# A change to a kernel

A Trainium2 kernel in Tile for eight cores. Each change is traced through the code before it is run; then its result is given, and at the end why.

## The inputs

From the reference program:

~~~python
D_MODEL = 1024
BATCH = 1
SEQ = 512
DEPTH = 2
CHUNK = 64
EPS = 1e-6
N_A_LAYERS = DEPTH // 2
N_B_LAYERS = DEPTH - N_A_LAYERS
SSM_EXPAND = 2
D_INNER = SSM_EXPAND * D_MODEL
SSM_HEAD_DIM = 64
N_SSM_HEADS = D_INNER // SSM_HEAD_DIM
N_SSM_GROUPS = 8
HEADS_PER_GROUP = N_SSM_HEADS // N_SSM_GROUPS
D_STATE = 128
SSM_CONV = 4
D_CONV_CH = D_INNER + 2 * N_SSM_GROUPS * D_STATE
D_IN_PROJ = D_INNER + D_CONV_CH + N_SSM_HEADS
ATT_HEAD_DIM = 64
N_Q_HEADS = D_MODEL // ATT_HEAD_DIM
N_KV_HEADS = 4
Q_PER_KV = N_Q_HEADS // N_KV_HEADS
Q_DIM = N_Q_HEADS * ATT_HEAD_DIM
KV_DIM = N_KV_HEADS * ATT_HEAD_DIM
WINDOW = 128
WINDOW_CHUNKS = WINDOW // CHUNK
D_FF = 2816
FFN_CONV = 3
kernel_name = "yoco_mamba2_swa_sink_convffn"
~~~

The reference program's inputs, by name, type and shape, before any split over the cores:

~~~text
x: bfloat16 [1, 512, 1024]
a_norm_pre: bfloat16 [1, 1024]
a_in_proj: bfloat16 [1, 1024, 6176]
a_conv_w: bfloat16 [1, 4, 4096]
a_conv_b: bfloat16 [1, 4096]
a_dt_bias: bfloat16 [1, 32]
a_a_log: bfloat16 [1, 32]
a_d_skip: bfloat16 [1, 32]
a_gate_norm: bfloat16 [1, 2048]
a_out_proj: bfloat16 [1, 2048, 1024]
a_norm_post: bfloat16 [1, 1024]
kv_norm: bfloat16 [1024]
w_kv: bfloat16 [1024, 512]
b_kv: bfloat16 [512]
b_norm_pre: bfloat16 [1, 1024]
w_q: bfloat16 [1, 1024, 1024]
b_q: bfloat16 [1, 1024]
sinks: bfloat16 [1, 16]
w_o: bfloat16 [1, 1024, 1024]
b_o: bfloat16 [1, 1024]
b_norm_post: bfloat16 [1, 1024]
f_norm_pre: bfloat16 [2, 1024]
f_up: bfloat16 [2, 1024, 5632]
f_conv_w: bfloat16 [2, 3, 5632]
f_conv_b: bfloat16 [2, 5632]
f_down: bfloat16 [2, 2816, 1024]
f_norm_post: bfloat16 [2, 1024]
~~~

## The kernel

This version passes the check below. Parts that the changes do not touch are left out, as marked.

~~~python
from concourse import mybir
import concourse.bass as bass
AX = ("core_a", "core_b", "hbm")
ACT = mybir.ActivationFunctionType
ALU = mybir.AluOpType
BF = mybir.dt.bfloat16
F32 = mybir.dt.float32
LN2 = 0.6931471805599453
def input_shard_spec():
    return {
        "a_out_proj": (None, AX, None),
        "f_down": (None, AX, None),
        "w_q": (None, None, AX),
        "b_q": (None, AX),
        "w_o": (None, AX, None),
        "sinks": (None, AX),
        "a_dt_bias": (None, AX),
        "a_a_log": (None, AX),
        "a_d_skip": (None, AX),
        "a_gate_norm": (None, AX),
    }
class Tl:
    def __init__(self, make, shape, dt, tag, bufs, psum):
        self.make, self.shape, self.dt, self.tag, self.bufs, self.psum = make, list(shape), dt, tag, bufs, psum
        self.real, self.hist, self.ops, self.no, self.bank = None, [], [], 0, None
    def get(self):
        if self.real is None:
            self.real = self.make()
        return self.real
    def __getitem__(self, idx):
        return Vw(self, [], [(0, n) for n in self.shape])[idx]
class Vw:
    def __init__(self, tile, chain, reg):
        self.tile, self.chain, self.reg = tile, chain, reg
    def _n(self, m, *a, **k):
        return Vw(self.tile, self.chain + [(m, a, k)], self.reg)
# ... lines 37 to 49 left out
    def rearrange(self, *a, **k):
        return self._n("rearrange", *a, **k)
    def unsqueeze(self, *a):
        return self._n("unsqueeze", *a)
    def to_broadcast(self, *a):
        return self._n("to_broadcast", *a)
    def mat(self):
        x = self.tile.get()
        for m, a, k in self.chain:
            x = getattr(x, m)(*a, **k)
        return x
    def free(self):
        n = 1
        for lo, hi in self.reg[1:]:
            n *= hi - lo
        return n
    def inner(self):
        return len(self.chain) > 1 and self.chain[-1][0] == "to_broadcast" and self.chain[-2][1] == (2,)
    def small(self):
        return self.tile.dt == BF and not self.tile.psum
def hit(a, b):
    return all(x[0] < y[1] and y[0] < x[1] for x, y in zip(a, b))
def covers(a, b):
    return all(x[0] <= y[0] and y[1] <= x[1] for x, y in zip(a, b))
class Op:
    __slots__ = ("alts", "deps", "i", "start", "end", "inst", "first", "need", "eng", "after", "lat", "nd", "succ", "bank", "ord", "pr")
class Sched:
    def __init__(self, real):
        self.real, self.ops, self.rot, self.late = real, [], {}, 0
    def tile(self, t):
        if t.tag is not None:
            ring = self.rot.setdefault(t.tag, [])
            t.no = len(ring)
            ring.append(t)
    def add(self, alts, writes, reads, after=(), lat=0):
        o = Op()
        o.pr = len(self.ops) + self.late
        o.alts, o.i, o.after, o.lat, o.inst = alts, len(self.ops), list(after), lat, None
        o.first, o.need, o.succ, o.bank, o.ord = [], [], [], None, []
        deps = {d: 1 for d in o.after}
        for v, w in [(r, False) for r in reads] + [(x, True) for x in writes]:
            t = v.tile
            if not t.ops and t.tag is not None:
                o.first.append(t)
            elif t.tag is not None and t.ops[0] is not o:
                o.ord.append(t.ops[0])
            t.ops.append(o)
            vreg = [(0, n) for n in t.shape] if t.psum else v.reg
            for reg, d, dw in t.hist:
                if (dw or w) and d is not o and hit(reg, vreg):
                    deps[d] = 1
            if w:
                t.hist = [h for h in t.hist if not covers(vreg, h[0]) or h[1] is o]
            t.hist.append((vreg, o, w))
        o.deps = list(deps)
        self.ops.append(o)
        return o
    def gap(self, d, o, e):
        if d.eng == e:
            return 0 if e == "pe" else (120 if e != "sp" else 0)
        if d.eng == "pe" or e == "pe":
            return 200
        return 130
    def run(self):
        ops = self.ops
        firsts = {}
        for t_ops in ops:
            for t in t_ops.first:
                ring = self.rot[t.tag]
                if t.no > 0:
                    p = ring[t.no - 1].ops
                    if p and p[0] is not t_ops:
                        t_ops.ord.append(p[0])
                if t.no >= t.bufs:
                    t_ops.need.extend(x for x in ring[t.no - t.bufs].ops if x is not t_ops)
        for o in ops:
            al = {d: 1 for d in o.deps}
            al.update({d: 1 for d in o.need + o.ord})
            o.nd = len(al)
            for d in al:
                d.succ.append(o)
        free = {"pe": 0, "act": 0, "dve": 0, "pool": 0, "sp": 0, "dma": 0}
        cand = [o for o in ops if o.nd == 0]
        for o in ops:
            o.eng = None
        order, opened, queue = [], set(), []
        while cand:
            best = None
            for o in cand:
                if o.bank and o.bank[1] and o.bank[0] in opened:
                    continue
                ch = None
                for e, c, f in o.alts:
                    r = free[e]
                    for d in o.deps:
                        r = max(r, d.end + self.gap(d, o, e))
                    for d in o.need:
                        r = max(r, d.end + self.gap(d, o, e))
                    for d in o.ord:
                        r = max(r, d.start)
                    if e == "sp" and len(queue) >= 8:
                        r = max(r, queue[-8])
                    if ch is None or r + c < ch[0] + ch[2]:
                        ch = (r, e, c, f)
                k = (ch[0], o.pr)
                if best is None or k < best[0]:
                    best = (k, o, ch)
            _, o, (r, e, c, f) = best
            if o.bank:
                (opened.discard if o.bank[2] else opened.add)(o.bank[0])
            o.eng, o.start = e, r
            free[e] = r + c
            o.end = r + c
            if o.lat:
                s = max(free["dma"], r + c + (700 if e == "pool" else 1500))
                free["dma"] = s + o.lat
                o.end = s + o.lat + 700
                if e == "sp":
                    queue.append(o.end)
            order.append((o, f))
            cand.remove(o)
            for x in o.succ:
                x.nd -= 1
                if x.nd == 0:
                    cand.append(x)
        if len(order) != len(ops):
            raise RuntimeError("the operations wait for each other")
        return order
def mat(x):
    if isinstance(x, Vw):
        return x.mat()
    return x
class Eng:
    def __init__(self, S, name):
        self._S, self._name = S, name
    def __getattr__(self, m):
        def call(*a, **k):
            o = self._S.add([self._alt(m, a, k)], *self._rw(m, a, k))
            if self._name == "pe" and a[0].tile.tag != "ps_y":
                t = a[0].tile
                tr = m == "transpose"
                o.bank = (t.bank or id(t), tr or k["start"], tr or k["stop"])
        return call
    def _rw(self, m, a, k):
        w, r = [], []
        for i, x in enumerate(a):
            if isinstance(x, Vw):
                (w if i == 0 else r).append(x)
        for n, x in k.items():
            if isinstance(x, Vw):
                (w if n in ("out", "accum_out") else r).append(x)
        if m == "matmul" and not k.get("start"):
            r.append(a[0])
        return w, r
    def _alt(self, m, a, k):
# ... lines 205 to 217 left out
        elif e == "dve":
# ... lines 219 to 221 left out
            elif m == "tensor_reduce":
                c = 70 + 1.04 * r[0].free()
            elif m == "reciprocal":
                c = 70 + 6.3 * n
            else:
                c = 70 + (0.52 if allbf else 1.04) * n
                if m == "tensor_scalar":
                    c += 55
        else:
            c = 90 + (0.95 if m in ("tensor_copy", "memset") else 2.1) * n
        real = self._S.real[e]
        def emit():
            return getattr(real, m)(*[mat(x) for x in a], **{q: mat(x) for q, x in k.items()})
        return e, c, emit
def kernel(tc, ins, outs):
# ... lines 237 to 239 left out
    NB = 2
    TB = 512 // NB
    OW = TB // 8
    NCH = TB // 128
    NQC = TB // 64
    GROUP = [list(range(8))]
    W3 = (128, 128, 96)
    SC = 2.0 ** -64
    EPS = 1e-6
    S = Sched({"pe": nc.tensor, "act": nc.scalar, "dve": nc.vector, "pool": nc.gpsimd, "sp": nc.sync})
    vec, act, pe, pool_e = Eng(S, "dve"), Eng(S, "act"), Eng(S, "pe"), Eng(S, "pool")
    ENG = {"dve": vec, "act": act, "pool": pool_e}
    def either(m, *a, engs=("dve", "pool"), **k):
        S.add([ENG[e]._alt(m, a, k) for e in engs], *vec._rw(m, a, k))
    def cp(o, i, engs=("act", "dve")):
        alts = [ENG[e]._alt("activation", (o, i, ACT.Copy), {}) if e == "act" else ENG[e]._alt("tensor_copy", (o, i), {})
                for e in engs]
        S.add(alts, [o], [i])
    es = ExitStack()
    with es:
        pp = es.enter_context(tc.sbuf_pool(name="pers", bufs=1))
        wk = es.enter_context(tc.sbuf_pool(name="work", bufs=2))
        ps = es.enter_context(tc.psum_pool(name="ps", bufs=1))
        def T(name, shape, dt=BF):
            t = Tl(None, shape, dt, None, 1, False)
            t.real = pp.tile(list(shape), dt, name=name)
            return t
        def Wt(tag, shape, dt=BF, bufs=2):
            t = Tl(lambda: wk.tile(list(shape), dt, name=tag, tag=tag, bufs=bufs), shape, dt, tag, bufs, False)
            S.tile(t)
            return t
        def P(tag, shape, dt=F32):
            tag = {"pj": "aux", "nrm": "aux", "cp": "ch", "cr": "ch"}.get(tag, tag)
            bufs = {"mm": 3, "aux": 3, "y": 1, "ch": 1}[tag]
            t = Tl(lambda: ps.tile(list(shape), dt, name=tag, tag=tag, bufs=bufs), shape, dt, "ps_" + tag, bufs, True)
            S.tile(t)
            return t
        nc.scalar.preload_act_table_set("natural_log_exp_and_others")
        pid = nc.sync.partition_id()
        kvh = pid // 2
        def ld(dst, src, after=(), eng="sp"):
            shp = 1
            for lo, hi in dst.reg:
                shp *= hi - lo
            holder = []
            def emit():
                inst = S.real[eng].dma_start(out=dst.mat(), in_=src)
                for g in after:
                    tc.add_manual_dep(inst.ins, g.inst.ins.name, mybir.DependencyInfo(
                        mybir.DependencyClass.Sync, mybir.DependencyReason.DATA), reason="keep the DMA queues free")
                return inst
            return S.add([(eng, 360 if eng == "sp" else 100, emit)], [dst], [], after=after, lat=shp * 2 / 340 + 20)
        xtp = [Wt("sb", [128, 2, 1024]) for _ in range(2)]
        prm = T("prm", [128, 128])
# ... lines 294 to 299 left out
        def ldin(off, width, dst):
            ld(win[:, :, dst:dst + width], ip[:, bass.ds(pid * width + off, width)].rearrange("(k p) c -> p k c", p=128))
# ... lines 302 to 345 left out
        ag = [[T(f"ag{s}_{b}", [128, 2, 8, 4, OW]) for b in range(NB)] for s in range(2)] * 2
        rs = [[T(f"rs{s}_{b}", [128, 2, 8, 4 * OW]) for b in range(NB)] for s in range(2)] * 2
        fin = rs[2]
        a0 = [T(f"a0_{b}", [128, 8, TB]) for b in range(NB)]
        g0 = T("g0", [128, 8], F32)
        pt = P("aux", [128, 128], BF)
        pe.transpose(pt[:, 0:8], prm[0:8, :], ident[0:8, 0:8])
        vec.tensor_copy(g0[:], pt[:, 0:8])
        def xnorm(i):
            x = xtp[i // 2][:, i % 2, :]
            junk = Wt("junk", [128, 1024], bufs=2)
            ss = T(f"xss{i}", [128, 1], F32)
            a1 = (junk[:], x, ACT.Square), dict(accum_out=ss[:])
            a2 = (junk[:], x, 1.0, x), dict(op0=ALU.mult, op1=ALU.mult, accum_out=ss[:])
            S.add([act._alt("activation", *a1), vec._alt("scalar_tensor_tensor", *a2)], *act._rw("activation", *a1))
            act.activation(ss[:], ss[:], ACT.Ln, scale=1.0 / 1024, bias=epsc[:])
            act.activation(ss[:], ss[:], ACT.Exp, scale=-0.5)
            vec.tensor_scalar(x, x, ss[:], None, op0=ALU.mult)
            p = P("aux", [128, 8, 128], BF)
            for k in range(8):
                pe.transpose(p[:, k, :], xtp[i // 2][:, i % 2, k * 128:(k + 1) * 128], ident[:])
            o = slice((i % 2) * 128, (i % 2) * 128 + 128)
            vec.tensor_tensor(a0[i // 2][:, 0:4, o], p[:, 0:4, :], g0[:, 0:4].unsqueeze(2).to_broadcast([128, 4, 128]),
                              op=ALU.mult)
            for k in range(4, 8):
                act.activation(a0[i // 2][:, k, o], p[:, k, :], ACT.Copy, scale=g0[:, k:k + 1])
# ... lines 372 to 398 left out
        for i in (0, 1):
            vec.tensor_scalar(diagD[:, i, :], ident[:], dcol[:, i:i + 1], None, op0=ALU.mult)
        allb = [t.real[:] for grp in (ag[:2], rs[:2]) for l in grp for t in l]
        cc = es.enter_context(tc.collective(replica_groups=GROUP, shared_outs=allb, sems=15 * NB))
        sem_i = [0]
        def xchg(dst, src, lat, **k):
            s = cc.sems[sem_i[0]]
            sem_i[0] += 1
            def emit():
                d = dst.mat()
                n = cc.remote_dma_broadcast_einops(d, src.mat(), remote_sem=s, **k)
                cc.wait_inc(s, n, acquire=[d])
            last = [d for _, d, w in src.tile.hist if w][-1]
            S.add([("pool", 150, emit)], [dst], [src], lat=lat)
            return last
        def bcast(dst, src, h):
            return xchg(dst[:, h, :, :, :], src[:, h * 4:h * 4 + 4, :], 728, repeat="R p k t -> S p R k t")
        def a2a(dst, src, h):
            return xchg(dst[:, h, :, :], src[:, h, :, :, :].rearrange("p s k t -> p (s k t)"), 728,
                        rearrange="R p (S f) -> S p R f")
        def sigmoid(v, w, tag="th"):
            e = Wt(tag + "e", [128, TB], F32, 4)
            act.activation(e[0:w, :], v, ACT.Exp, scale=-1.0)
            act.activation(e[0:w, :], e[0:w, :], ACT.Ln, scale=2.0 ** -64, bias=l64[0:w, 0:1])
            act.activation(e[0:w, :], e[0:w, :], ACT.Exp, scale=-1.0)
            return e
        hres = [[T(f"h{i}_{b}", [128, 8, OW], F32) for b in range(NB)] for i in range(2)]
        prmT = T("prmT", [128, 128], F32)
        def gain(r):
            return prmT[:, r:r + 8]
        def rstd(src, tag, p):
            sq = Wt("sq", [128, 8, OW])
            act.activation(sq[:], src, ACT.Square)
            p = p[:, 8, :]
            for k in range(8):
                pe.matmul(p, lhsT=onesk[:], rhs=sq[:, k, :], start=(k == 0), stop=(k == 7))
            r = Wt("r" + tag, [128, OW], F32)
            act.activation(r[:], p, ACT.Ln, bias=epsc[:])
            act.activation(r[:], r[:], ACT.Exp, scale=-0.5)
            return r
        def norm_send(b, h, g, dst):
            hw = h
            if g is not None:
                hw = Wt("hw", [128, 8, OW], F32, 1)
                vec.tensor_tensor(hw[:], h[:], gain(g).unsqueeze(2).to_broadcast([128, 8, OW]), op=ALU.mult)
            r = rstd(h[:], "n", P("cp", [128, 9, OW]))
            hn = Wt("hn", [128, 8, OW])
            for x in (0, 1):
                kx = slice(x * 4, x * 4 + 4)
                vec.tensor_tensor(hn[:, kx, :], hw[:, kx, :], r[:].unsqueeze(1).to_broadcast([128, 4, OW]), op=ALU.mult)
                bcast(dst, hn, x)
        def reduce_residual(b, recv, hin, hout, g, bias):
            pt = P("cp", [128, 9, OW])
            p = pt[:, 0:8, :]
            for x in (0, 1):
                px = pt[:, x * 4:x * 4 + 4, :]
                for R in range(8):
                    pe.matmul(px, lhsT=ident[:], rhs=recv[:, x, R, :].rearrange("p (k t) -> p k t", k=4),
                              start=(R == 0), stop=(R == 7 and not bias))
                if bias:
                    pe.matmul(px, lhsT=ident[:], rhs=bo_b[:, x * 4:x * 4 + 4, :], start=False, stop=True)
            r = rstd(p, "m", pt)
            mw = Wt("mw", [128, 8, OW], F32)
            vec.tensor_tensor(mw[:], p, gain(g).unsqueeze(2).to_broadcast([128, 8, OW]), op=ALU.mult)
            vec.tensor_tensor(mw[:], mw[:], r[:].unsqueeze(1).to_broadcast([128, 8, OW]), op=ALU.mult)
            vec.tensor_tensor(hout, hin[:], mw[:], op=ALU.add)
        def proj_out(b, s, lhs):
            sb = Wt("sb", [128, 2, 8, 4, OW], BF, 2)
            for kk in range(4):
                p = P("pj", [128, 2, TB])
                for i, (w, x) in enumerate(lhs):
                    for j in (0, 1):
                        pe.matmul(p[:, j, :], lhsT=w(kk * 2 + j), rhs=x, start=(i == 0 and j == 0),
                                  stop=(i == len(lhs) - 1 and j == 1), skip_group_check=True)
                o = (kk % 2) * 2
                cp(sb[:, kk // 2, :, o:o + 2, :].rearrange("p s k t -> p k s t"),
                   p[:].rearrange("p k (s t) -> p k s t", s=8))
                if kk % 2 == 1:
                    last = a2a(rs[s][b], sb, kk // 2)
            return last
        def big(p, w, c0, cw_, mv):
            for k in range(8):
                pe.matmul(p, lhsT=w[:, k, c0:c0 + cw_], rhs=mv[k], start=(k == 0), stop=(k == 7))
        def agmv(a):
            return [a[:, k // 4, :, k % 4, :] for k in range(8)]
        prevU = [None] * 4
        H = [T(f"H{i}", [128, 4, 64], F32) for i in range(2)]
        st = {"Hb": None, "hidx": 0}
        dtl, xz = {}, {}
        def mam_in(b):
            mv = [a0[b][:, k, :] for k in range(8)]
            xbc = []
            def xtile(i):
                p = P("mm", [128, TB])
                big(p[:], win, 256 + i * 128, 128, mv)
                U = Wt(f"U{i}", [128, TB + 3])
                if b == 0:
                    pool_e.memset(U[:, 0:3], 0.0)
                else:
                    cp(U[:, 0:3], prevU[i][:, TB:TB + 3], ("act", "dve", "pool"))
                prevU[i] = U
                cp(U[:, 3:TB + 3], p[:])
                pv = P("mm", [128, TB])
                pe.matmul(pv[:], lhsT=cbr[:, i * 128:(i + 1) * 128], rhs=one256[:], start=True, stop=False)
                for j in range(4):
                    pe.matmul(pv[:], lhsT=dg[:, i, j, :], rhs=U[:, j:j + TB], start=False, stop=(j == 3))
                th = sigmoid(pv[:], 128)
                o = Wt(f"xbc{i}", [128, TB])
                vec.scalar_tensor_tensor(o[:], pv[:], SC, th[:], op0=ALU.mult, op1=ALU.mult)
                xbc.append(o)
            xtile(0)
            xtile(1)
# ... lines 511 to 519 left out
            def b4(x):
                return x.unsqueeze(1).to_broadcast([128, NCH, 4])
# ... lines 522 to 524 left out
            act.activation(e[:], e[:], ACT.Ln, bias=1.0)
            vec.scalar_tensor_tensor(dt[:], v[:], 0.0, e[:], op0=ALU.max, op1=ALU.add)
            vec.scalar_tensor_tensor(dA[:], dt[:], -1.0, b4(abc[:]), op0=ALU.mult, op1=ALU.mult)
            dhl = T(f"dhl{b}", [128, 2, NCH, 4])
            vec.tensor_copy(dhl[:, 0, :, :], dA[:])
            vec.tensor_tensor(dhl[:, 1, :, :], dA[:], dhl[:, 0, :, :], op=ALU.subtract)
            pc = P("nrm", [128, NCH, 8])
            pe.matmul(pc[:, :, 0:4], lhsT=tri32[:], rhs=dA[:], start=True, stop=True, skip_group_check=True)
            pe.matmul(pc[:, :, 4:8], lhsT=ones32[:], rhs=dA[:], start=True, stop=True, skip_group_check=True)
            cs = T(f"cs{b}", [128, NCH, 8], F32)
            vec.tensor_copy(cs[:], pc[:])
# ... lines 536 to 543 left out
            for i in range(2):
                p = P("mm", [128, TB])
                big(p[:], win, i * 128, 128, mv)
                th = sigmoid(p[:], 128)
                z = Wt(f"zs{i}", [128, TB], F32)
                vec.scalar_tensor_tensor(z[:], th[:], SC, p[:], op0=ALU.mult, op1=ALU.mult)
                zs.append(z)
            xz[b] = (xbc, zs)
        def mam_ssd(b):
            xbc, zs = xz[b]
            Bt, Ct = xbc[2], xbc[3]
            dt, dhl, cs, dec = dtl[b]
            ly = P("y", [128, 2, TB])
            for i in range(2):
                pe.matmul(ly[:, i, :], lhsT=diagD[:, i, :], rhs=xbc[i][:], start=(i == 0), stop=False, skip_group_check=True)
            for c in range(NCH):
                cs_ = slice(c * 128, (c + 1) * 128)
                bcp = P("aux", [128, 4, 128])
                for j in range(4):
                    for hl in (0, 1):
                        pe.matmul(bcp[:, j, :], lhsT=dhl[:, hl, c, j:j + 1].to_broadcast([128, 128]), rhs=tri[:],
                                  start=(hl == 0), stop=(hl == 1))
                seg = Wt("seg", [128, 4, 128], F32)
                for j in range(4):
                    vec.tensor_scalar(seg[:, j, :], bcp[:, j, :], cs[:, c, j:j + 1], 0.0, op0=ALU.subtract, op1=ALU.min)
                E = Wt("E", [128, 4, 128])
                act.activation(E[:], seg[:], ACT.Exp)
                first = b == 0 and c == 0
                if not first:
                    eB = Wt("eB", [128, 4, 128], bufs=1)
                    act.activation(eB[:], bcp[:], ACT.Exp)
                pc = P("nrm", [128, 128])
                pe.matmul(pc[:], lhsT=Bt[:, cs_], rhs=Ct[:, cs_], start=True, stop=True, skip_group_check=True)
                tp = P("aux", [128, 384], BF)
                for i in range(3):
# ... lines 579 to 605 left out
                M = Wt("M", [128, 4, 128])
                vec.tensor_tensor(M[:], E[:], cbm[:].unsqueeze(1).to_broadcast([128, 4, 128]), op=ALU.mult)
                if not first:
                    CE = Wt("CE", [128, 4, 128], bufs=1)
# ... lines 610 to 638 left out
        def ldrow(r, src, n):
            ld(prm[r:r + n, :], src)
# ... lines 641 to 658 left out
        for l in (0, 1):
            fup.append(T(f"fup{l}", [128, 8, 704]))
            fdn.append(T(f"fdn{l}", [128, 3, 1024]))
        def ld_fup(l, g, kh, after=()):
            ld(fup[l][:, kh * 4:kh * 4 + 4, g * 352:g * 352 + 352],
               ins["f_up"][l, kh * 512:kh * 512 + 512, bass.ds(pid * 352 + g * 2816, 352)].rearrange("(k p) c -> p k c", p=128),
               after)
        def ld_fdn(l, after=()):
            ld(fdn[l][:, 0:2, :], ins["f_down"][l, 0:256, :].rearrange("(k p) c -> p k c", p=128), after)
            ld(fdn[l][0:96, 2, :], ins["f_down"][l, 256:352, :], after)
        for g in (0, 1):
            for kh in (0, 1):
# ... lines 671 to 678 left out
            ld(wkv0[:, :, g, :], ins["w_kv"][:, bass.ds(kvh * 64 + g * 256, 64)].rearrange("(k p) c -> p k c", p=128))
        wq = T("wq", [128, 8, 128])
        ld(wq[:], ins["w_q"][0].rearrange("(k p) c -> p k c", p=128))
        wo = T("wo", [128, 1024])
        ld(wo[:], ins["w_o"][0])
        def late_params():
            pt = P("aux", [128, 128], BF)
            pe.transpose(pt[:], prm[:], ident[:])
            vec.tensor_copy(prmT[:], pt[:])
            px = P("aux", [128, 8, NB * OW], BF)
            for k in range(8):
                pe.transpose(px[:, k, :], xs[:, k * 128:(k + 1) * 128], ident[0:NB * OW, 0:NB * OW])
            for b in range(NB):
                cp(hres[0][b][:], px[:, :, b * OW:(b + 1) * OW])
        late_params()
        fcT = [T(f"fcT{l}", [128, 6, 4], F32) for l in (0, 1)]
        def ffn_params():
            for l in (0, 1):
                pt = P("aux", [128, 6, 4], BF)
                for g in (0, 1):
                    for i, w in enumerate(W3):
                        o = g * 352 + i * 128
                        pe.transpose(pt[0:w, g * 3 + i, :], fcv[:, l, o:o + w], ident[0:4, 0:4])
                for g in (0, 1):
                    vec.tensor_copy(fcT[l][:, g * 3:g * 3 + 2, :], pt[:, g * 3:g * 3 + 2, :])
                    vec.tensor_copy(fcT[l][0:96, g * 3 + 2, :], pt[0:96, g * 3 + 2, :])
# ... lines 705 to 708 left out
        mam_ssd(0)
        reduce_residual(0, rs[0][0], hres[0][0], hres[1][0][:], 8, False)
        norm_send(0, hres[1][0], 16, ag[1][0])
        ffn_params()
        mam_in(1)
        mam_ssd(1)
        reduce_residual(1, rs[0][1], hres[0][1], hres[1][1][:], 8, False)
        norm_send(1, hres[1][1], 16, ag[1][1])
        bo_b = T("bo_b", [128, 8, OW])
        wk_d = T("wk_d", [128, 8, 128])
        wv_d = T("wv_d", [128, 8, 128])
        gb = T("gb", [128, 16])
        bq8 = T("bq8", [128, 1], F32)
        def attn_weights():
            pool_e.tensor_copy(bo_b[:], prmT[:, 72:80].unsqueeze(2).to_broadcast([128, 8, OW]))
            vec.tensor_copy(gb[:], prmT[:, 48:64])
            vec.tensor_scalar(bq8[:], prmT[:, 82:83], 0.125, None, op0=ALU.mult)
            for k in range(0, 8, 2):
                either("tensor_tensor", wq[:, k:k + 2, :], wq[:, k:k + 2, :],
                       gb[:, k:k + 2].unsqueeze(2).to_broadcast([128, 2, 128]), op=ALU.mult)
                for g, dst in ((0, wk_d), (1, wv_d)):
                    for d in (0, 1):
                        either("tensor_tensor", dst[:, k:k + 2, d * 64:d * 64 + 64], wkv0[:, k:k + 2, g, :],
                               gb[:, 8 + k:10 + k].unsqueeze(2).to_broadcast([128, 2, 64]), op=ALU.mult)
        fprev = {}
        def ffn(l, b, s, a):
            lhs = []
            mv = agmv(a)
            f = fcT[l]
            for i, w in enumerate(W3):
                vals = []
                for g in (0, 1):
                    p = P("mm", [128, TB])
                    big(p[0:w, :], fup[l], g * 352 + i * 128, w, mv)
                    t = g * 3 + i
                    U = Wt(f"fU{t}", [128, TB + 2])
                    if b == 0:
                        pool_e.memset(U[:, 0:2], 0.0)
                    else:
                        cp(U[0:w, 0:2], fprev[(l, t)][0:w, TB:TB + 2], ("act", "dve", "pool"))
                    fprev[(l, t)] = U
                    cp(U[0:w, 2:TB + 2], p[0:w, :], ("act",))
                    cv = Wt(f"fcv{g}", [128, TB], F32)
                    a1 = (cv[0:w, :], U[0:w, 0:TB], ACT.Identity), dict(bias=f[0:w, t, 3:4], scale=f[0:w, t, 0:1])
                    a2 = (cv[0:w, :], U[0:w, 0:TB], f[0:w, t, 0:1], f[0:w, t, 3:4]), dict(op0=ALU.mult, op1=ALU.add)
                    S.add([act._alt("activation", *a1), pool_e._alt("tensor_scalar", *a2)], *act._rw("activation", *a1))
                    vec.scalar_tensor_tensor(cv[0:w, :], U[0:w, 1:TB + 1], f[0:w, t, 1:2], cv[0:w, :], op0=ALU.mult,
                                             op1=ALU.add)
                    o = cv if g == 0 else Wt("fval", [128, TB])
                    vec.scalar_tensor_tensor(o[0:w, :], p[0:w, :], f[0:w, t, 2:3], cv[0:w, :], op0=ALU.mult, op1=ALU.add)
                    vals.append(o)
                th = sigmoid(vals[0][0:w, :], w)
                sg = Wt("sg", [128, TB])
                vec.scalar_tensor_tensor(sg[0:w, :], th[0:w, :], SC, vals[0][0:w, :], op0=ALU.mult, op1=ALU.mult)
                gt = Wt(f"gt{i}", [128, TB])
                either("tensor_tensor", gt[0:w, :], sg[0:w, :], vals[1][0:w, :], op=ALU.mult)
                lhs.append((lambda m, i=i, w=w: fdn[l][0:w, i, m * 128:(m + 1) * 128], gt[0:w, :]))
            return proj_out(b, s, lhs)
        ffn(0, 0, 1, ag[1][0])
        reduce_residual(0, rs[1][0], hres[1][0], hres[0][0][:], 32, False)
        norm_send(0, hres[0][0], None, ag[2][0])
        ffn(0, 1, 1, ag[1][1])
        S.late = 500
        attn_weights()
        S.late = 0
        reduce_residual(1, rs[1][1], hres[1][1], hres[0][1][:], 32, False)
        norm_send(1, hres[0][1], None, ag[2][1])
        KT = T("KT", [128, 512])
        NT = 4
        V = [T(f"V{i}", [128, 128]) for i in range(NT)]
        Vx = [T(f"Vx{i}", [128, 128]) for i in range(NT)]
# ... lines 780 to 783 left out
        for b in range(NB):
# ... lines 785 to 795 left out
            big(p[:], wv_d, 0, 128, mv)
            vT = Wt("vT", [128, TB], bufs=1)
            act.activation(vT[:], p[:], ACT.Identity, bias=prmT[:, 84:85])
            sc = P("aux", [128, NQC, 128])
# ... lines 800 to 839 left out
            for q in range(NQC):
                c = b * NQC + q
                v = V[c // 2] if c % 2 == 1 else Vx[c // 2]
                pe.matmul(op[:, q, :, :], lhsT=v[:], rhs=pT[:, q, :], start=True, stop=True, skip_group_check=True)
            oT = Wt("oT", [128, NQC, 64])
            for h in (0, 1):
                sl = slice(64 * h, 64 * h + 64)
                cp(oT[sl, :, :], op[sl, :, h, :])
            proj_out(b, 2, [(lambda m: wo[:, m * 128:(m + 1) * 128], oT[:].rearrange("p c q -> p (c q)"))])
            reduce_residual(b, rs[2][b], hres[0][b], hres[1][b][:], 64, True)
            norm_send(b, hres[1][b], 24, ag[3][b])
        def store(dst, src):
            S.add([("sp", 360, lambda: nc.sync.dma_start(out=dst, in_=src.mat()))], [], [src], lat=200)
        for b in range(NB):
            ffn(1, b, 3, ag[3][b])
            hf = Wt("hf", [128, 8, OW])
            reduce_residual(b, rs[3][b], hres[1][b], hf[:], 40, False)
            po = P("aux", [128, 256], BF)
            for k in range(8):
# ... lines 859 to 862 left out
            vec.tensor_copy(ot[:], po[:])
            fv = fin[b][:].rearrange("p h r f -> p (h r f)").rearrange("p (r f) -> p r f", r=8)
            xchg(fv, ot[:], 1456, repeat="R p f -> S p R f")
            for q in range(4):
                store(out[0, b * TB:(b + 1) * TB, q * 256:(q + 1) * 256].rearrange("(R t) c -> t R c", t=OW),
                      fin[b][q * OW:(q + 1) * OW].rearrange("p h r f -> p (h r f)").rearrange("p (r f) -> p r f", r=8))
        order = S.run()
        E = mybir.EngineType
        with tc.manual_schedule(engines={E.PE, E.Activation, E.DVE, E.Pool, E.SP}):
            last_y = max(j for j, (o, _) in enumerate(order) if any(t.tag == "ps_y" and o in t.ops for t in S.rot["ps_y"]))
            warm, pe_end = None, 0
            for j, (o, f) in enumerate(order):
                if o.eng == "pe":
                    if j > last_y and o.start - pe_end > 600:
                        if warm is None:
                            warm = ps.tile([128, 256], F32, name="warm", tag="y", bufs=1)
                        for _ in range(min(24, int((o.start - pe_end - 200) / 220))):
                            nc.tensor.matmul(warm[:], lhsT=ident.real[:], rhs=wo.real[:, 0:256], start=True, stop=True)
                    pe_end = o.end
                o.inst = f()
~~~

## The check

Each version is built for the chip and then run in the instruction-level simulator with its race detector on. The run must end, and the outputs must be finite and agree with the reference within bounds. A version can fail by a data race, a semaphore race, a deadlock, NaN or inf, wrong values, a read of memory that it has not written, or a refusal by the build. The simulator fills memory that was never written with NaN and refuses most reads of bytes that still belong to an earlier tile. Tile gives a tile its slot at its first write; tiles of one tag take their slots in the order in which the code first writes them, while other ready work may be reordered; a deadlock over slots is found when the kernel is built. The race detector takes semaphore waits and drains, with what follows from them, as order. Queue order serves between TensorE's matmuls and transposes, except in the row-tile case below; on another engine it does not order a compute instruction's write after an earlier compute instruction's read, whatever the distance. It also counts as data races, when nothing orders them, two engines on one PSUM bank and 32-partition quadrant, reads included; two matmuls from different row tiles of one tiling mode into one bank and quadrant; and two Pool instructions in which different Q7 cores both read or both write the same 16 partitions, the cores being counted from each operand's start partition. A wait on an engine's compute instruction covers its earlier compute instructions. Most reads of SBUF or PSUM bytes last written under another tensor's name are refused, padding included.

## Change 1, to the kernel above

~~~diff
--- before.py
+++ after.py
@@ -5,6 +5,29 @@
 ALU = mybir.AluOpType
 BF = mybir.dt.bfloat16
 F32 = mybir.dt.float32
+LATE = [
+    -70, 0, -680, 60, -573, -536, 64, -86, 7, 134, 144, 227, 240, 147, 144, 147, 153, 153, 33, 153, 267, 147, 157, 144,
+    -453, 147, -123, 187, -259, -16, 218, -566, -857, -557, -557, 37, -603, -606, -563, -603, -566, -896, -516, -1466,
+    -566, -1169, -869, -1216, -1430, -1577, -2147, -1857, -2184, -1434, -651, -564, 27, 13, -14, 7, 10, 7, -3, -3, -127,
+    -143, -157, 16, -284, 10, -137, -381, -375, -388, -84, -4, 16, 100, 90, 133, 133, 97, 67, -3, 0, 0, -3, 0, 0, 10,
+    10, 10, 10, 10, -440, -440, -440, -450, -1050, -1050, -1050, -453, -303, -561, -1771, -993, -833, -843, -996, -393,
+    207, -610, -430, -913, 0, 654, 44, -286, -239, -53, -63, 250, 730, 440, 527, 190, 220, 200, -310, 170, 20, 103, -10,
+    0, -30, -20, -10, -7, -37, 113, 0, 0, -377, -57, -37, -120, -417, -40, -260, -43, -20, -170, -170, 20, 60, 253, 53,
+    20, 13, 46, -37, -114, 0, -10, -1444, -10, -10, -160, -10, -13, 23, 20, -10, 14, 11, -282, 21, 381, 244, 1441, -496,
+    -7, 0, 10, 10, 90, 10, -190, 331, 341, -519, -479, -1116, 90, 10, 10, 10, 10, 90, -439, -172, -472, -169, -519,
+    -122, 340, 237, 840, 180, -870, 343, 343, 343, -47, 363, 13, 13, 569, 753, 423, 226, -227, 386, 33, 486, 426, 123,
+    123, 403, -187, 446, 926, 936, 256, 14, -96, -1179, -269, -710, -213, 230, -283, 100, 294, 291, -307, -297, -297,
+    -387, -124, 16, 234, 0, 0, 0, 0, 0, 0, 0, 0, 0, 0, 0, 3, 3, 3, 3, 3, 3, 3, 3, 3, -6, -6, -7, 910, 613, 1150, 283,
+    583, 880, 886, 1186, 880, 883, 1450, 1193, 2123, 2413, 567, 567, 744, 744, 1393, 700, -13, -200, -110, -90, 110, 37,
+    -920, -1100, -1144, -908, -881, -233, -1401, -738, -18, -471, -351, -804, -154, 1257, 427, 1100, 473, 833, 1330,
+    1316, 1506, 2343, 1623, 887, 2087, 1323, -600, 310, 130, 177, 414, -383, -1363, -407, 30, 30, 30, 30, 30, 30, 30,
+    30, 30, 30, 30, 30, 30, 30, 30, 30, 30, 0, 0, 0, -374, -1281, -497, -611, -597, -1117, -1117, -1117, -527, -527,
+    -1127, -1127, -2110, -2870, -2030, -550, 0, 0, -130, -100, -110, 70, -667, -700, -710, -520, -430, -663, 73, -480,
+    33, 930, 790, 350, 197, -103, -450, 750, 527, 104, -700, 394, 131, 588, 1, 531, 291, 608, 608, 210, 80, -640, -543,
+    -307, -307, -550, -930, -463, -600, -570, 50, 20, -63, 40, -44, -44, -47, -47, -10, -30, -57, -21, 116, 119, 116,
+    36, 46, 59, 56, 356, 56, 56, -94, 56, 56, -24, -27, -27, -44, -44, 69, 66, 66, 66, 66, 6, 326, 486, 789, 636, 486,
+    -124, 476, -724, -757, -947, -677, -677, -540, -570, -570, 30, 30, 0, -147, 0, 10, 20,
+]
 LN2 = 0.6931471805599453
 def input_shard_spec():
     return {
@@ -72,18 +95,20 @@
 def covers(a, b):
     return all(x[0] <= y[0] and y[1] <= x[1] for x, y in zip(a, b))
 class Op:
-    __slots__ = ("alts", "deps", "i", "start", "end", "inst", "first", "need", "eng", "after", "lat", "nd", "succ", "bank", "ord", "pr")
+    __slots__ = ("alts", "deps", "i", "start", "end", "inst", "first", "need", "eng", "after", "lat", "nd", "succ", "bank", "ord", "seg", "pr")
 class Sched:
-    def __init__(self, real):
-        self.real, self.ops, self.rot, self.late = real, [], {}, 0
+    def __init__(self, real, late):
+        self.real, self.ops, self.rot, self.late, self.n = real, [], {}, late, 0
     def tile(self, t):
         if t.tag is not None:
             ring = self.rot.setdefault(t.tag, [])
             t.no = len(ring)
             ring.append(t)
+    def seg(self):
+        self.n += 1
     def add(self, alts, writes, reads, after=(), lat=0):
         o = Op()
-        o.pr = len(self.ops) + self.late
+        o.seg = self.n
         o.alts, o.i, o.after, o.lat, o.inst = alts, len(self.ops), list(after), lat, None
         o.first, o.need, o.succ, o.bank, o.ord = [], [], [], None, []
         deps = {d: 1 for d in o.after}
@@ -110,51 +135,90 @@
         if d.eng == "pe" or e == "pe":
             return 200
         return 130
+    def prepare(self):
+        ops, clo = self.ops, {}
+        for o in ops:
+            m = 0
+            for d in o.deps:
+                m |= clo[d.i] | (1 << d.i)
+            clo[o.i] = m
+            for d in {d: 1 for d in o.deps + o.ord}:
+                d.succ.append(o)
+        self.pre = {}
+        for ring in self.rot.values():
+            for t in ring:
+                m = 0
+                for x in t.ops:
+                    m |= clo[x.i]
+                self.pre[t] = [u for u in ring if u is not t and m >> u.ops[0].i & 1]
+                if t.no and t.tag.startswith(("U", "fU", "Hb")):
+                    self.pre[t].append(ring[t.no - 1])
+                t.ops = list({x: 1 for x in t.ops})
     def run(self):
-        ops = self.ops
-        firsts = {}
-        for t_ops in ops:
-            for t in t_ops.first:
-                ring = self.rot[t.tag]
-                if t.no > 0:
-                    p = ring[t.no - 1].ops
-                    if p and p[0] is not t_ops:
-                        t_ops.ord.append(p[0])
-                if t.no >= t.bufs:
-                    t_ops.need.extend(x for x in ring[t.no - t.bufs].ops if x is not t_ops)
+        ops, pre, gap = self.ops, self.pre, self.gap
+        n = len(self.late)
         for o in ops:
-            al = {d: 1 for d in o.deps}
-            al.update({d: 1 for d in o.need + o.ord})
-            o.nd = len(al)
-            for d in al:
-                d.succ.append(o)
+            o.nd = len({d: 1 for d in o.deps + o.ord})
+            o.eng, o.pr = None, o.i + (self.late[o.seg] if o.seg < n else 0)
+        held, rings = set(), {t: [] for t in self.rot}
         free = {"pe": 0, "act": 0, "dve": 0, "pool": 0, "sp": 0, "dma": 0}
-        cand = [o for o in ops if o.nd == 0]
+        order, opened, queue, cand = [], set(), [], {}
+        def enter(o):
+            rs = []
+            for e, c, f in o.alts:
+                r = 0
+                for d in o.deps:
+                    x = d.end + gap(d, o, e)
+                    if x > r:
+                        r = x
+                for d in o.ord:
+                    if d.start > r:
+                        r = d.start
+                rs.append((r, e, c, f))
+            cand[o.i] = (o, rs)
         for o in ops:
-            o.eng = None
-        order, opened, queue = [], set(), []
+            if o.nd == 0:
+                enter(o)
         while cand:
             best = None
-            for o in cand:
+            for o, rs in cand.values():
                 if o.bank and o.bank[1] and o.bank[0] in opened:
                     continue
+                need = ()
+                if o.first:
+                    bad = False
+                    for t in o.first:
+                        ring = rings[t.tag]
+                        if len(ring) >= t.bufs:
+                            need = need + tuple(ring[-t.bufs].ops)
+                        for u in pre[t]:
+                            if u not in held:
+                                bad = True
+                                break
+                    if bad or any(x.eng is None for x in need):
+                        continue
                 ch = None
-                for e, c, f in o.alts:
-                    r = free[e]
-                    for d in o.deps:
-                        r = max(r, d.end + self.gap(d, o, e))
-                    for d in o.need:
-                        r = max(r, d.end + self.gap(d, o, e))
-                    for d in o.ord:
-                        r = max(r, d.start)
-                    if e == "sp" and len(queue) >= 8:
-                        r = max(r, queue[-8])
+                for r, e, c, f in rs:
+                    if free[e] > r:
+                        r = free[e]
+                    for d in need:
+                        x = d.end + gap(d, o, e)
+                        if x > r:
+                            r = x
+                    if e == "sp" and len(queue) >= 8 and queue[-8] > r:
+                        r = queue[-8]
                     if ch is None or r + c < ch[0] + ch[2]:
                         ch = (r, e, c, f)
                 k = (ch[0], o.pr)
                 if best is None or k < best[0]:
-                    best = (k, o, ch)
-            _, o, (r, e, c, f) = best
+                    best = (k, o, ch, need)
+            if best is None:
+                raise RuntimeError("the operations wait for each other")
+            _, o, (r, e, c, f), need = best
+            o.need = list(need)
+            for t in o.first:
+                rings[t.tag].append(t)
+                held.add(t)
             if o.bank:
                 (opened.discard if o.bank[2] else opened.add)(o.bank[0])
             o.eng, o.start = e, r
@@ -167,11 +231,11 @@
                 if e == "sp":
                     queue.append(o.end)
             order.append((o, f))
-            cand.remove(o)
+            del cand[o.i]
             for x in o.succ:
                 x.nd -= 1
                 if x.nd == 0:
-                    cand.append(x)
+                    enter(x)
         if len(order) != len(ops):
             raise RuntimeError("the operations wait for each other")
         return order
@@ -246,7 +310,7 @@
     W3 = (128, 128, 96)
     SC = 2.0 ** -64
     EPS = 1e-6
-    S = Sched({"pe": nc.tensor, "act": nc.scalar, "dve": nc.vector, "pool": nc.gpsimd, "sp": nc.sync})
+    S = Sched({"pe": nc.tensor, "act": nc.scalar, "dve": nc.vector, "pool": nc.gpsimd, "sp": nc.sync}, LATE)
     vec, act, pe, pool_e = Eng(S, "dve"), Eng(S, "act"), Eng(S, "pe"), Eng(S, "pool")
     ENG = {"dve": vec, "act": act, "pool": pool_e}
     def either(m, *a, engs=("dve", "pool"), **k):
@@ -267,12 +331,14 @@
         def Wt(tag, shape, dt=BF, bufs=2):
             t = Tl(lambda: wk.tile(list(shape), dt, name=tag, tag=tag, bufs=bufs), shape, dt, tag, bufs, False)
             S.tile(t)
+            S.seg()
             return t
         def P(tag, shape, dt=F32):
             tag = {"pj": "aux", "nrm": "aux", "cp": "ch", "cr": "ch"}.get(tag, tag)
             bufs = {"mm": 3, "aux": 3, "y": 1, "ch": 1}[tag]
             t = Tl(lambda: ps.tile(list(shape), dt, name=tag, tag=tag, bufs=bufs), shape, dt, "ps_" + tag, bufs, True)
             S.tile(t)
+            S.seg()
             return t
         nc.scalar.preload_act_table_set("natural_log_exp_and_others")
         pid = nc.sync.partition_id()
@@ -352,6 +418,7 @@
         pe.transpose(pt[:, 0:8], prm[0:8, :], ident[0:8, 0:8])
         vec.tensor_copy(g0[:], pt[:, 0:8])
         def xnorm(i):
+            S.seg()
             x = xtp[i // 2][:, i % 2, :]
             junk = Wt("junk", [128, 1024], bufs=2)
             ss = T(f"xss{i}", [128, 1], F32)
@@ -417,6 +484,7 @@
             return xchg(dst[:, h, :, :], src[:, h, :, :, :].rearrange("p s k t -> p (s k t)"), 728,
                         rearrange="R p (S f) -> S p R f")
         def sigmoid(v, w, tag="th"):
+            S.seg()
             e = Wt(tag + "e", [128, TB], F32, 4)
             act.activation(e[0:w, :], v, ACT.Exp, scale=-1.0)
             act.activation(e[0:w, :], e[0:w, :], ACT.Ln, scale=2.0 ** -64, bias=l64[0:w, 0:1])
@@ -437,6 +505,7 @@
             act.activation(r[:], r[:], ACT.Exp, scale=-0.5)
             return r
         def norm_send(b, h, g, dst):
+            S.seg()
             hw = h
             if g is not None:
                 hw = Wt("hw", [128, 8, OW], F32, 1)
@@ -448,6 +517,7 @@
                 vec.tensor_tensor(hn[:, kx, :], hw[:, kx, :], r[:].unsqueeze(1).to_broadcast([128, 4, OW]), op=ALU.mult)
                 bcast(dst, hn, x)
         def reduce_residual(b, recv, hin, hout, g, bias):
+            S.seg()
             pt = P("cp", [128, 9, OW])
             p = pt[:, 0:8, :]
             for x in (0, 1):
@@ -463,6 +533,7 @@
             vec.tensor_tensor(mw[:], mw[:], r[:].unsqueeze(1).to_broadcast([128, 8, OW]), op=ALU.mult)
             vec.tensor_tensor(hout, hin[:], mw[:], op=ALU.add)
         def proj_out(b, s, lhs):
+            S.seg()
             sb = Wt("sb", [128, 2, 8, 4, OW], BF, 2)
             for kk in range(4):
                 p = P("pj", [128, 2, TB])
@@ -486,9 +557,11 @@
         st = {"Hb": None, "hidx": 0}
         dtl, xz = {}, {}
         def mam_in(b):
+            S.seg()
             mv = [a0[b][:, k, :] for k in range(8)]
             xbc = []
             def xtile(i):
+                S.seg()
                 p = P("mm", [128, TB])
                 big(p[:], win, 256 + i * 128, 128, mv)
                 U = Wt(f"U{i}", [128, TB + 3])
@@ -550,6 +623,7 @@
                 zs.append(z)
             xz[b] = (xbc, zs)
         def mam_ssd(b):
+            S.seg()
             xbc, zs = xz[b]
             Bt, Ct = xbc[2], xbc[3]
             dt, dhl, cs, dec = dtl[b]
@@ -682,6 +756,7 @@
         wo = T("wo", [128, 1024])
         ld(wo[:], ins["w_o"][0])
         def late_params():
+            S.seg()
             pt = P("aux", [128, 128], BF)
             pe.transpose(pt[:], prm[:], ident[:])
             vec.tensor_copy(prmT[:], pt[:])
@@ -693,6 +768,7 @@
         late_params()
         fcT = [T(f"fcT{l}", [128, 6, 4], F32) for l in (0, 1)]
         def ffn_params():
+            S.seg()
             for l in (0, 1):
                 pt = P("aux", [128, 6, 4], BF)
                 for g in (0, 1):
@@ -720,6 +796,7 @@
         gb = T("gb", [128, 16])
         bq8 = T("bq8", [128, 1], F32)
         def attn_weights():
+            S.seg()
             pool_e.tensor_copy(bo_b[:], prmT[:, 72:80].unsqueeze(2).to_broadcast([128, 8, OW]))
             vec.tensor_copy(gb[:], prmT[:, 48:64])
             vec.tensor_scalar(bq8[:], prmT[:, 82:83], 0.125, None, op0=ALU.mult)
@@ -732,6 +809,7 @@
                                gb[:, 8 + k:10 + k].unsqueeze(2).to_broadcast([128, 2, 64]), op=ALU.mult)
         fprev = {}
         def ffn(l, b, s, a):
+            S.seg()
             lhs = []
             mv = agmv(a)
             f = fcT[l]
@@ -768,9 +846,7 @@
         reduce_residual(0, rs[1][0], hres[1][0], hres[0][0][:], 32, False)
         norm_send(0, hres[0][0], None, ag[2][0])
         ffn(0, 1, 1, ag[1][1])
-        S.late = 500
         attn_weights()
-        S.late = 0
         reduce_residual(1, rs[1][1], hres[1][1], hres[0][1][:], 32, False)
         norm_send(1, hres[0][1], None, ag[2][1])
         KT = T("KT", [128, 512])
@@ -866,6 +942,7 @@
             for q in range(4):
                 store(out[0, b * TB:(b + 1) * TB, q * 256:(q + 1) * 256].rearrange("(R t) c -> t R c", t=OW),
                       fin[b][q * OW:(q + 1) * OW].rearrange("p h r f -> p (h r f)").rearrange("p (r f) -> p r f", r=8))
+        S.prepare()
         order = S.run()
         E = mybir.EngineType
         with tc.manual_schedule(engines={E.PE, E.Activation, E.DVE, E.Pool, E.SP}):
~~~

### Trace

1. The diff, in order.
 - `LATE`: a list of integers, later added to an operation's index as priority.
 - `Op.__slots__`: gains `seg`; `pr` stays.
 - `Sched.__init__`, `seg()`, `add`: a segment counter `n`; `o.seg = self.n` replaces the `pr` assignment.
 - `prepare()`: dependency closures, successor lists, `pre[t]` (tiles of one tag that must be placed before `t`), deduplicated `t.ops`.
 - `run()`: slot rings are built as operations are chosen, instead of from creation order.
 - `S.seg()` calls in `Wt`, `P` and the helpers. `S.late = 500` and its reset are removed. `S.prepare()` precedes `S.run()`.
 - No shape, access pattern, semaphore, pool tag, buffer count or instruction is changed; only emission order and engine choice can differ.

2. Are the new names all set before use? `o.pr` is set in `run()` for every operation before the `while`. `o.eng = None` is set there too, so `x.eng is None` is readable. The guard `if o.seg < n else 0` covers any excess of segments over the list. `S.seg` is a method while `o.seg` belongs to `Op`, and the tile named `seg` in `mam_ssd` is a local. `self.late` is only read as a list now that both `S.late` assignments are gone.

3. Is the ready count consistent? `prepare` appends `o` once per unique member of `deps + ord`; `run` sets `o.nd` to the length of the same set. When a member is chosen `x.nd -= 1`, and at zero `enter(x)` computes times from `d.end` and `d.start`, which exist by then. Emission is therefore a topological order of data dependencies. `deps` point to lower indices, so `clo[d.i]` exists.

4. Can a tile take a slot still in use? With a tag of `bufs=2`: first tile, `len(ring)=0`, no need. Second, 1, no need. Third, `len(ring) >= 2` gives `need = ring[-2].ops`, the first tile in the new order, and `any(x.eng is None for x in need)` skips the candidate until all of its accesses are emitted. A middle tile n waits on n-2; the last does likewise. Tile objects are made lazily by `get()` at emission, so the builder's first-write order equals the `rings` order. For `ps_ch`, bufs 1, each tile waits for the one before it. An access of an old tile after its slot is given is excluded, and Tile makes the release waits.

5. Can an operation sit in its own `need`? The old code excluded it; the new one does not. That takes an operation that reads the tile `bufs` back while first writing the new one. `cp(U[:, 0:3], prevU[i]...)` reads `ring[-1]` of a two-slot ring, and the same holds for `fU`. The one-slot tags `hw`, `vT`, `eB`, `CE` and `ch` are first written from other tags in the printed lines. Nothing printed falls into it.

6. Can the halo tiles be taken out of order? At b = 0 `pool_e.memset(U[:, 0:2], 0.0)` has no data dependency, so layer 1's `fU` could otherwise be placed ahead of layer 0's b = 1. The line `if t.no and t.tag.startswith(("U", "fU", "Hb"))` puts the previous tile first. Layer 1, b = 0 is then the third and waits for all accesses of the first.

7. Can the greedy choice lock itself? `best is None` raises at build. Take `ch` (1 slot) against `sq` (2 slots): `norm_send(0)` may hold an `sq` while `reduce_residual(1)` holds `ch` and needs an `sq`. One `sq` is free, so it proceeds, writes `hout`, and frees `ch`. A second pending `norm_send` arises only after that. For `mm`, `pv` waits for its `p` through `pre`, since `p`'s first matmul is its ancestor. In `proj_out`, `sb` is preceded by the two `xtp` tiles, whose uses end in `xnorm`. Outside the `U`, `fU` and `Hb` tags, mutual `pre` entries would need two tiles of one tag each with an access depending on the other's first write; none appears in the printed code. Attention and parts of `mam_in` and `mam_ssd` are left out, so this stays open there. `u.ops[0]` would also fail on an unused tile; every printed one has an access.

8. PSUM groups. The test `o.bank[1] and o.bank[0] in opened` is kept, so a second `start` never enters an open tile. `add` widens PSUM regions to the whole tile, so writes and reads of a tile keep traced order against each other. In `proj_out` only `i == 0 and j == 0` starts; the j = 1 columns find clear bits and overwrite, as the Trainium skill's PSUM page describes for disjoint columns. Two engines reading one bank are serialised by Tile's bank tracking.

9. Cross-core reuse under the new order: `ag[3]` is `ag[1]`, `rs[2]` and `fin` are `rs[0]`. Could a peer write `ag[3][b]` while this core still reads `ag[1][b]`? The peer sends after reducing `rs[2][b]`, which includes this core's `proj_out`, which follows from `ag[2][b]`, hence from `rs[1][b]`, hence from this core's `ffn(0, b)` matmuls. Both halves feed `hout`. The `rs[0]` to `rs[2]` and `fin` chains close the same way, through data and received semaphores, not emission order.

10. Semaphores and remote order. Each `xchg` captures its own `s = cc.sems[sem_i[0]]` at trace time, so reordering cannot make two exchanges share one. All cores run the same Pool order, so a blocking `wait_inc` meets peers' matching send.

11. The warm-up matmul reads `wo.real`. Is it written first? It appears only past `last_y`, the last access of a `y` tile; the `wo` load has no `after`, and SP picks by earliest start, among weight loads totalling some tens of microseconds. Both Mamba blocks' accesses of their `y` tiles lie no later than `last_y`, so the load is emitted earlier and Tile orders it.

12. Engine order: no printed `pool` alternative begins off partition 0, so Q7 core shares line up; off TensorE, same-engine hazards get Tile's waits whatever the order.

13. Weighing: the riskiest new freedom is slot order by choice; it is closed by `need = need + tuple(ring[-t.bufs].ops)` with the `eng is None` test. The remaining doubt is a build-time lock in the greedy choice around unseen lines, ahead of an ordering race. The forecast is a pass.

Verdict before the run: it passes the check (chance of passing: 83 in 100).

### Result

The version passed the check.

## Why change 1 passed

A near version deadlocked:

~~~text
concourse.bass_interp.DeadlockException: Deadlock detected!
Tile fU0_1107 (needed by I-1108, InstTensorCopy from kernel.py::294) is waiting for a slot of tag 'fU0' (without tag= or offset=, a tile's tag is its name) of pool 'work' (bufs=2); all of that tag's slots are held by fU0_243, fU0_251.
Tile mm_1120 (needed by I-1121, InstMatmult from kernel.py::294) is waiting for a slot of tag 'mm' (without tag= or offset=, a tile's tag is its name) of pool 'ps' (bufs=3); all of that tag's slots are held by mm_1067, mm_1084, mm_1102.
If the tiles on a line above must be live at the same time, raise bufs= for their tag or give some of them another tag.
[cut]
~~~

From that version to this one (the hunks that bear on the fault; one other is left out):

~~~diff
--- before.py
+++ after.py
@@ -150,4 +152,6 @@
                     m |= clo[x.i]
                 self.pre[t] = [u for u in ring if u is not t and m >> u.ops[0].i & 1]
+                if t.no and t.tag.startswith(("U", "fU", "Hb")):
+                    self.pre[t].append(ring[t.no - 1])
                 t.ops = list({x: 1 for x in t.ops})
     def run(self):
@@ -187,5 +191,5 @@
                         ring = rings[t.tag]
                         if len(ring) >= t.bufs:
-                            need = need + tuple(x for x in ring[-t.bufs].ops if x is not o)
+                            need = need + tuple(ring[-t.bufs].ops)
                         for u in pre[t]:
                             if u not in held:
~~~

The easiest place to break was the two-slot `fU` ring under choice-time slots. At b = 0 `pool_e.memset(U[:, 0:2], 0.0)` has no data dependency, so layer 1's first tile can take a slot before layer 0's b = 1 tile. Then `cp(U[0:w, 0:2], fprev[(l, t)][0:w, TB:TB + 2], ...)` first-writes a third tile while both slots are held, by the tile it reads and by layer 1's first tile: the slot of the tile it reads waits for the copy's own read. The rule is in the code and the message: a slot is given at first write, after all accesses of the old holder.

Here `self.pre[t].append(ring[t.no - 1])` fixes the order layer 0 b = 0, b = 1, layer 1 b = 0, b = 1. Each halo copy reads `ring[-1]`, while `need`, once both slots are taken, names `ring[-2]`.

The near version lacks that line, and its `if x is not o` dropped the copy from its own `need`, so the scheduler emitted it. I-1108, an InstTensorCopy, must be the halo copy, since the other copy into `fU` runs on `act` only. fU0_243 and fU0_251 are likely the two layers' b = 0 tiles; the `mm` line likely follows from the stall. Removing only the filter would leave the copy unchosen and meet the `RuntimeError` instead (not run).

On a chip. No chip run of this version is shown, and a pass in the simulator leaves that open.

The trace in hindsight. The forecast was right. Steps 5 and 6 together decided it: 5 names the self-wait, and 6 quotes the line that keeps the tile read at `ring[-1]`. For `fU`, step 5's "reads `ring[-1]`" holds only through that line; each `U` tag has only its two tiles, which the data already orders. Step 13 ranks `need` as the closing line, but `need` alone cannot order the ring.

Step 10 is false in "a blocking `wait_inc`": `cc.wait_inc(s, n, acquire=[d])` only declares the count and holds no engine; later accesses of `d` wait for it.

Step 7 left greedy locks around unseen lines open; the pass settles them for this `LATE` list only. Step 11's "some tens of microseconds" is a guess. Step 1's "only emission order and engine choice can differ" is false: the number and place of the warm-up matmuls come from the schedule's PE gaps (`o.start - pe_end > 600`), so they can change too. Step 5 counts `CE` among the printed first writes, but its first write is in the lines left out.

To carry over. When a scheduler assigns ring slots at choice time, check each operation that reads one tile of a tag while first-writing another: the order must keep the tile read out of the slot being taken, and a filter that drops the operation from its own wait list hides the cycle.
